# A change to a kernel

A Trainium2 kernel in raw Bass. Each change is traced through the code before it is run; then its result is given, and at the end why.

## The inputs

From the reference program:

~~~python
D_MODEL = 1024
BATCH = 1
SEQ = 256
DEPTH = 2
N_A_LAYERS = max(1, DEPTH // 2)
N_B_LAYERS = DEPTH - N_A_LAYERS
D_RNN = 1536
N_RNN_BLOCKS = 16
RNN_BLOCK = D_RNN // N_RNN_BLOCKS
CONV_WIDTH = 4
RGLRU_C = 8.0
D_FF = -(-8 * D_MODEL // (3 * 256)) * 256
N_HEADS = 16
N_KV_GROUPS = 4
HEADS_PER_GROUP = N_HEADS // N_KV_GROUPS
D_QK = 96
D_V = 64
ROPE_DIMS = D_QK // 4
ROPE_THETA = 500000.0
CMP_BLOCK = 32
CMP_STRIDE = 16
CMP_HIDDEN = 256
SEL_BLOCK = 64
SEL_TOPK = 8
WINDOW = 512
Q_BLOCK = 128
N_BRANCH = 3
EPS = 1e-6
N_MIXERS = 2
N_A = (DEPTH + 1) // N_MIXERS
N_B = DEPTH // N_MIXERS
S5_WIDTH = D_MODEL
S5_GROUP = 16
S5_GROUPS = S5_WIDTH // S5_GROUP
S5_STATE = 64
S5_CHUNK = 128
S5_DT_MIN = 1e-3
S5_DT_MAX = 1e-1
N_HEADS_2 = 8
HEAD_DIM = D_MODEL // N_HEADS_2
ATTN_WIDTH = N_HEADS_2 * HEAD_DIM
MOBA_BLOCK = 256
MOBA_TOPK = 3
ROT_DIM = HEAD_DIM // 4
D_FF_2 = 2816
MACARON_WEIGHT = 0.5
_drawn_inputs = setup_inputs
def setup_inputs(seed=0):
    out = dict(first_inputs(seed))
    for name, value in second_inputs(seed + 1).items():
        if name != "x":
            out[name + "_2"] = value
    return out
def setup_inputs(seed=0):
    import zlib
    import numpy as np
    out = dict(_drawn_inputs(seed))
    spreads = {}
    factors = {'norm_g': 3.683,
     'a_conv_b': 3.6,
     'a_b_ra': 8.0,
     'a_b_ix': 8.0,
     'kv_norm_g': 8.0,
     'cmp_pos_k': 8.0,
     'cmp_pos_v': 3.093,
     'b_gate_bias': 8.0,
     'ffn_norm_2': 3.506,
     'mix_norm_2': 5.904,
     's5_a_re_2': 8.0,
     's5_b_re_2': 2.892,
     's5_b_im_2': 2.913,
     's5_c_re_2': 2.963,
     's5_c_im_2': 2.906,
     'moba_q_norm_2': 8.0,
     'moba_k_norm_2': 8.0}
    for name, (base, spread) in spreads.items():
        noise = np.random.default_rng([zlib.crc32(name.encode()), seed]).standard_normal(out[name].shape)
        drawn = base * np.exp(spread * noise) if base else spread * noise
        out[name] = __import__('jax').numpy.asarray(drawn.astype(out[name].dtype))
    for name, factor in factors.items():
        out[name] = (out[name] * factor).astype(out[name].dtype)
    return out
~~~

## The kernel

This version passes the check below. Parts that the changes do not touch are left out, as marked.

~~~python
from contextlib import ExitStack
import numpy as np
import concourse.bass as bass
import concourse.mybir as mybir
ALU = mybir.AluOpType
ACT = mybir.ActivationFunctionType
AX = mybir.AxisListType
F32 = mybir.dt.float32
F32R = mybir.dt.float32r
I32 = mybir.dt.int32
P = 128
T = 256
D = 1024
KT = D // P
FF = 2816
FT = FF // P
PAIRS = FT // 2
EPS = 1e-6
RT = 12
GT = 3
CONV_AT = (3, 5, 9, 11)
GATES_AT = (7, 10, 13, 16)
DECAYS_AT = (8, 13, 15, 17)
ROOTS_AT = (8, 13, 15, 18)
RECUR_AT = (8, 13, 16)
TAIL = 18
REC_BANKS = (5, 6)
GELU_AT = {19: (0, 1), 20: (2,), 21: (3,), 22: (4,)}
FINISH_AT = (21, 22)
RAW = 4
SPLIT = 4
BODY = 4
FIRST_BANK = {"ffn": 5, "nsa": 5, "moba": 6, "s5": 0}
NH = 16
NG = 4
CB = 32
CS = 16
NC = (T - CB) // CS + 1
NA_CMASK = 3 * T + P
NA_TAB = NA_CMASK + 2 * NC
MO_TAB = 3 * T + P
NA_V_BANKS = ((5, 6), (7, 3))
NA_Q_BANKS = (2, 3, 0, 2, 1, 3)
NA_Q_FREED = {3: 0, 5: 1}
GLU_BANKS = (0, 1, 2, 3, 5, 6, 7, 4)
MO_V_BANKS = ((0, 1), (6, 7), (6, 7), (6, 7))
# ... lines 47 to 70 left out
for _name, _n in (("norm_00", 8), ("norm_01", 8), ("norm_10", 8), ("norm_11", 8), ("kv", 8), ("final", 8),
# ... lines 72 to 74 left out
    VEC[_name] = (sum(n for _, n in VEC.values()), _n)
NVEC = sum(n for _, n in VEC.values())
HALF = {"w8": 8 * P, "w22": 11 * P, "w12": 6 * P}
UNIT_MAX = 2 * HALF["w22"]
def layer_plan():
    return [
# ... lines 81 to 88 left out
        dict(kind="moba", gain="mix_1", scale=1.0),
        dict(kind="ffn", gain="ffn_11", scale=0.5),
    ]
UNITS = {
# ... lines 93 to 96 left out
    "moba": [("w8", 16)],
}
def number_phases(phases):
    units, at = [], {k: 0 for k in HALF}
    hg = extra = 0
    for n, ph in enumerate(phases):
# ... lines 103 to 105 left out
        ph["norm"], ph["hw"] = n, n + extra
# ... lines 107 to 116 left out
    for ph in phases:
# ... lines 118 to 120 left out
def two_blocks(nc, ins, out, phases):
    units = number_phases(phases)
    n_halves = 2 * len(units)
    with ExitStack() as ctx:
# ... lines 125 to 136 left out
        class Region:
            def __init__(self, start, end):
                self.at, self.end = start, end
# ... lines 140 to 178 left out
        bank = [nc.alloc_psum_tensor(f"bank{b}", [P, 512], F32) for b in range(8)]
# ... lines 180 to 183 left out
        half_used = sem("half_used")
# ... lines 185 to 189 left out
        h_half = sem("h_half")
        h_written = sem("h_written")
# ... lines 192 to 211 left out
        for ph in phases:
# ... lines 213 to 221 left out
        def h_count(hw, m):
            return KT * hw + m + 1
# ... lines 224 to 263 left out
        hq = na.sb("hq", [P, 2, KT, T], F32R)
        hq_hi, hq_lo = hq[:, 0], hq[:, 1]
# ... lines 266 to 300 left out
        mo_o = mo.sb("mo_o", [P, 2, KT, T], F32R)
        mo_o_hi, mo_o_lo = mo_o[:, 0], mo_o[:, 1]
# ... lines 303 to 341 left out
        sc_read = sem("sc_read")
# ... lines 343 to 357 left out
        o_made = sem("o_made")
# ... lines 359 to 365 left out
        proj_n, turn_n, sub_n, job_n = {}, {}, {}, {}
        tot = [0, 0, 0, 0]
        for ph in phases:
            for k, table, c in ((0, proj_n, {"nsa": 16, "moba": 8}), (1, turn_n, {"nsa": 8, "moba": 8}),
                                (2, sub_n, {"nsa": 16, "moba": 4}), (3, job_n, {"nsa": 8, "moba": 4})):
# ... lines 371 to 373 left out
        class Attention:
            def __init__(self, kind):
                self.nsa = kind == "nsa"
                self.branches = 2 if self.nsa else 1
                self.jobs = 8 if self.nsa else 4
                self.steps = self.jobs * self.branches
                self.step0, self.job0 = sub_n[kind], job_n[kind]
                self.prob = prob if self.nsa else mo_prob
                self.prob_t = prob_t if self.nsa else mo_prob_t
                tab = na_tab if self.nsa else mo_tab
                self.mask_in, self.mask, self.mask_ident = tab[:, 2 * T:3 * T + P], mask_s[:, 0:T], mask_s[:, T:T + P]
                self.ident = tab[:, 3 * T:3 * T + P]
                self.o_hi, self.o_lo = (hq_hi, hq_lo) if self.nsa else (mo_o_hi, mo_o_lo)
# ... lines 387 to 400 left out
        swap_n = {"nsa": 0, "moba": 12 if "nsa" in sub_n else 0}
# ... lines 402 to 406 left out
        turn_q = {"nsa": 0, "moba": 8 if "nsa" in sub_n else 0}
        tok_n = {}
        for ph in phases:
            if ph["kind"] in ("nsa", "moba"):
# ... lines 411 to 559 left out
        def _(pool):
# ... lines 561 to 581 left out
            def move_weights(ph, slot):
                f = ph["prep"]
                tiles = PREP_TILES[f]
                if slot == 0:
                    pool.wait_ge(half_used, 2 * ph["u0"])
# ... lines 587 to 646 left out
            def load_tables(ph):
                if ph["u0"]:
                    pool.wait_ge(half_used, 2 * ph["u0"])
# ... lines 650 to 655 left out
            class Turns:
                def __init__(self, kind, tab, half_dim, swaps, turn):
                    self.tab, self.half, self.swaps, self.turn = tab, half_dim, swaps, turn
                    self.n_swaps, self.n_turns = swap_n[kind], turn_n[kind]
# ... lines 660 to 690 left out
            def nsa_phase(ph):
# ... lines 692 to 694 left out
                def load_compression(i):
                    pool.wait_ge(half_used, half0 + i)
# ... lines 697 to 714 left out
                pool.wait_ge(half_used, half0 + 15)
# ... lines 716 to 750 left out
            def moba_phase(ph):
# ... lines 752 to 754 left out
                for u in range(8):
                    x = qk_s[:, 2 * u:2 * u + 2, :]
                    items.append((x, x, (q_copied, turn_q["moba"] + u + 1)))
                Turns("moba", mo_tab, 16, mo_swap, mo_turn).run(items)
# ... lines 759 to 763 left out
            def load_parameters(ph):
                pool.wait_ge(half_used, 2 * ph["u0"])
# ... lines 766 to 778 left out
            def s5_phase(ph):
# ... lines 780 to 787 left out
                pool.wait_ge(half_used, 2 * ph["u0"])
# ... lines 789 to 803 left out
            for ph in phases:
# ... lines 805 to 808 left out
                if ph["kind"] == "moba":
# ... lines 810 to 820 left out
                if not ph["last"]:
                    sum_squares(ph["norm"] + 1, lambda m: pool.wait_ge(h_written, h_count(ph["hw"], m)), ph["next"] == "joint",
                                (lambda m: move_weights(ph, PAIRS + m)) if ph["prep"] is not None else None)
        @block.scalar
        def _(act):
            for i in range(2):
                act.dma_start(h[:, 4 * i:4 * i + 4, :], ins["x"][:, 4 * i:4 * i + 4, :]).then_inc(x_in[i], 16)
            def split_hi(half, it=0):
# ... lines 829 to 836 left out
                if half >= SPLIT:
                    act.wait_ge(half_used, half - SPLIT + 1 + 2 * BODY * it)
# ... lines 839 to 861 left out
            def after_tile(ph, m):
                if ph["next"]:
                    act.wait_ge(h_written, h_count(ph["hw"], m))
# ... lines 865 to 869 left out
                if ph["last"]:
                    act.wait_ge(h_written, h_count(ph["hw"], m))
                    act.dma_start(out[:, m, :], h[:, m, :]).then_inc(out_sent, 16)
            def project(ph, half0, per_tile):
                for m in range(KT):
                    for j in range(per_tile):
                        split_hi(half0 + m * per_tile + j + SPLIT)
                    if ph["tables"] and m == 5:
                        s5_table()
                    after_tile(ph, m)
            def ffn_phase(ph):
# ... lines 881 to 907 left out
                project(ph, half0 + 4 * PAIRS, 2)
            def rglru_phase(ph):
# ... lines 910 to 967 left out
                project(ph, half0 + 2 * RT, 2)
# ... lines 969 to 973 left out
            def attention(att, at_step, behind_exps={}):
                def exps(n):
                    job, branch, group, b, keys = att.step(n)
                    act.wait_ge(negmax, att.step0 + n + 1)
                    if n >= 3:
                        act.wait_ge(prob_turned, att.step0 + n - 2)
                    p = att.prob[n % 3]
                    banks = att.score_banks(n, keys)
                    for i in range(4):
                        per = 4 // len(banks)
                        scale = 1.0 if att.nsa else qk_rstd[:, b, 4 * group + i:4 * group + i + 1]
                        act.activation(p[:, i, 0:keys], banks[i // per][:, i % per, :], ACT.Exp, bias=neg_s[n % 2][:, i:i + 1], scale=scale,
                                       accum_out=den_s[n % 2][:, i:i + 1]).then_inc(exp_made, 1)
                def keep(n):
                    job, branch, group, b, keys = att.step(n)
                    act.wait_ge(prob_turned, att.step0 + n + 1)
                    before = n // att.branches - (1 if att.branches == 2 else 2)
                    if before >= 0:
                        act.wait_ge(pv_done, att.job0 + before + 1)
                    for kt in range(b + 1):
                        act.activation(att.prob_t[n % 2][:, kt, :, :], bank[5 + kt][:, :].rearrange("p (i q) -> p i q", i=4),
                                       ACT.Copy).then_inc(prob_kept, 1)
                def hi_of_o(job):
                    group, b = divmod(job, 2)
                    tiles, tokens = att.o_tile(group, b)
                    width = 2 * P if att.nsa else 4 * P
                    act.wait_ge(pv_done, att.job0 + job + 1)
                    act.activation(att.o_hi[:, tiles, tokens], bank[(7, 4)[job % 2]][:, 0:width].rearrange("p (a q) -> p a q", q=P),
                                   ACT.Copy).then_inc(ohi_made, 1)
                for n in range(att.steps + 1):
                    if n < att.steps:
                        exps(n)
                    if n in behind_exps:
                        behind_exps[n]()
                    if n >= 1:
                        keep(n - 1)
                    if n in at_step:
                        at_step[n]()
                    if n >= 2 and (n - 1) % att.branches == att.branches - 1 and (n - 1) // att.branches >= 1:
                        hi_of_o((n - 1) // att.branches - 1)
                hi_of_o(att.jobs - 1)
            def nsa_phase(ph):
# ... lines 1016 to 1032 left out
                def compressed_probs(part):
                    act.wait_ge(pc_turned, part + 1)
                    act.activation(prob_c[:, :, 2 * part:2 * part + 2, :], bank[6][:, :].rearrange("p (b g q) -> p b g q", b=2, g=2),
                                   ACT.Copy).then_inc(pc_kept, 1)
# ... lines 1037 to 1069 left out
                attention(att, {7: lambda: compressed_exps(1)},
                          {1: last_weights, 2: lambda: compressed_probs(0), 3: last_rows, 10: lambda: compressed_probs(1)})
                project(ph, half0 + 28, 1)
            def moba_phase(ph):
                half0 = 2 * ph["u0"]
                att = Attention("moba")
                for j in range(22):
# ... lines 1077 to 1079 left out
                    if j == 1:
                        root(ph["norm"])
                        root_by_token("moba")
# ... lines 1083 to 1097 left out
                attention(att, {}, {1: last_weights})
                project(ph, half0 + 24, 1)
# ... lines 1100 to 1112 left out
            def s5_phase(ph):
# ... lines 1114 to 1125 left out
                def hi_of_g(r):
                    if r == 0:
                        act.wait_ge(half_used, half0 + 8)
# ... lines 1129 to 1156 left out
                for mp in range(4):
                    if mp < 3:
                        split(12 + mp, 13 + mp)
                    act.wait_ge(half_used, half0 + 13 + mp)
# ... lines 1161 to 1167 left out
                project(ph, half0 + 16, 1)
# ... lines 1169 to 1179 left out
            for ph in phases:
# ... lines 1181 to 1186 left out
                elif ph["kind"] == "moba":
# ... lines 1188 to 1192 left out
        def _(dve):
# ... lines 1194 to 1213 left out
            def close_block():
                dve.wait_ge(jrms_made, 1)
                own(dve.reciprocal(joint_rstd[:, :], joint_rstd[:, :]))
                for m in range(KT):
                    dve.scalar_tensor_tensor(h[:, m, :], h[:, m, :], gain("final", m), joint_rstd[:, :],
                                             ALU.mult, ALU.mult).then_inc(h_written, 1)
            halves_added = [0]
            def twice(row):
                return row[:, None, :].broadcast_to([P, 2, T])
            def two(x):
                return x.rearrange("p (a t) -> p a t", a=2)
            def add_to_h(ph, m, psum):
                dve.scalar_tensor_tensor(h[:, m, :], psum[:, T:2 * T], ph["scale"], h[:, m, :], ALU.mult, ALU.add).then_inc(h_half, 1)
                halves_added[0] += 1
                dve.wait_ge(h_half, halves_added[0])
                dve.scalar_tensor_tensor(h[:, m, :], psum[:, 0:T], ph["scale"], h[:, m, :], ALU.mult, ALU.add)\
                   .then_inc(h_written, 1)
            def project(ph, half0, per_tile, banks=(2, 3)):
                for m in range(KT):
                    half = half0 + m * per_tile
                    if per_tile == 2:
                        split_lo(half + SPLIT)
                    dve.wait_ge(half_used, half + per_tile)
                    add_to_h(ph, m, bank[banks[m % 2]])
                    split_lo(half + per_tile - 1 + SPLIT)
                    if ph["next"]:
                        make_hg_lo(ph["next"], ph["next_hg"], m)
                    if ph["prep"] is not None:
                        make_weights(ph, PAIRS + m)
            def make_weights(ph, slot):
                f = ph["prep"]
                tiles = PREP_TILES[f]
                if f == 0:
                    if slot in TURNS_AT:
                        s5_turns(TURNS_AT.index(slot))
                    if slot == COEFS_AT:
                        s5_coefs()
                    if slot == POWERS_AT:
                        in_powers()
                    if slot == OUT_POWERS_AT:
                        out_powers()
                    if slot == ROWS_AT:
# ... lines 1256 to 1312 left out
            def ffn_phase(ph):
                half0 = 2 * ph["u0"]
                pairs0 = PAIRS * ph["f"]
                def pair(p, it=0):
# ... lines 1317 to 1324 left out
                    dve.wait_ge(half_used, half + 2 + 2 * BODY * it)
# ... lines 1326 to 1332 left out
                    dve.wait_ge(half_used, half + 4 + 2 * BODY * it)
# ... lines 1334 to 1356 left out
                project(ph, half0 + 4 * PAIRS, 2)
# ... lines 1358 to 1397 left out
            def rglru_phase(ph):
# ... lines 1399 to 1439 left out
                def keep_y(u):
                    dve.wait_ge(half_used, half0 + RT + 2 * u + 2)
# ... lines 1442 to 1447 left out
                for j in range(TAIL):
# ... lines 1449 to 1453 left out
                    if j < RT and j % 2:
# ... lines 1455 to 1459 left out
                        dve.wait_ge(half_used, half0 + j + 1)
# ... lines 1461 to 1496 left out
                project(ph, half0 + 2 * RT, 2, REC_BANKS)
# ... lines 1498 to 1501 left out
            def attention(att, at_step, behind_maxima={}):
                def maxima(n):
                    job, branch, group, b, keys = att.step(n)
                    dve.wait_ge(scores_done, att.step0 + n + 1)
                    banks = att.score_banks(n, keys)
                    per = 4 // len(banks)
                    several([dve.tensor_reduce(max_s[n % 2][:, per * a:per * a + per], x, AX.X, ALU.max) for a, x in enumerate(banks)])
# ... lines 1509 to 1526 left out
                def lo_of_o(job):
# ... lines 1528 to 1531 left out
                    dve.tensor_tensor(att.o_lo[:, tiles, tokens], bank[(7, 4)[job % 2]][:, 0:width].rearrange("p (a q) -> p a q", q=P),
                                      att.o_hi[:, tiles, tokens].bitcast(F32), ALU.subtract).then_inc(o_made, 1)
                split_jobs = 0
                for n in range(att.steps + 1):
# ... lines 1536 to 1541 left out
                    if n in at_step:
                        at_step[n]()
# ... lines 1544 to 1546 left out
                for job in range(split_jobs, att.jobs):
                    lo_of_o(job)
            def nsa_phase(ph):
# ... lines 1550 to 1571 left out
                def keep_queries(u):
                    dve.wait_ge(half_used, half0 + 16 + 2 * u + 2)
# ... lines 1574 to 1585 left out
                def masked_scores(part):
# ... lines 1587 to 1590 left out
                    for b in range(2):
                        for i in range(2):
                            dve.tensor_tensor(score_c[:, b, heads, 0:NC].rearrange("p (g e i) n -> p e g i n", g=2, e=2)[:, :, :, i, :],
                                              turned_c[:, P * (2 * b + i):P * (2 * b + i) + P].rearrange("p (e g n) -> p e g n", e=2, g=2)[:, :, :, 0:NC],
                                              na_tab[:, NA_CMASK + NC * b:NA_CMASK + NC * b + NC][:, None, None, :].broadcast_to([P, 2, 2, NC]),
                                              ALU.add).then_inc(sc_read, 1)
                def compressed_maxima(part):
                    heads = slice(8 * part, 8 * part + 8)
                    dve.wait_ge(sc_read, 4 * part + 4)
# ... lines 1600 to 1603 left out
                def compressed_probs(part):
                    heads = slice(8 * part, 8 * part + 8)
                    x, den = score_c[:, :, heads, 0:NC], cmp_den[:, :, heads]
                    dve.wait_ge(sc_exp, part + 1)
                    own(dve.tensor_reduce(den, x, AX.X, ALU.add))
                    own(dve.tensor_scalar(den, den, 0.5, None, ALU.max))
                    own(dve.reciprocal(den, den))
                    dve.wait_ge(gates_made, 1)
                    g0 = gates_s[:, :, :].rearrange("p b (h s) -> p b h s", s=3)[:, :, heads, 0]
                    own(dve.tensor_tensor(den, den, g0, ALU.mult))
                    dve.tensor_tensor(x, x, den[:, :, :, None].broadcast_to([P, 2, 8, NC]), ALU.mult).then_inc(pc_made, 1)
                spills_done(dve, len(PREP_TILES[0]))
                own(dve.memset(kc_raw[96:P, 3, :], 0.0))
                for j in range(26):
# ... lines 1618 to 1627 left out
                    if j in (1, 2, 4, 6, 8, 10, 12, 14):
                        dve.wait_ge(half_used, half0 + j + 1)
# ... lines 1630 to 1638 left out
                    if j in (12, 14):
                        dst, banks = (v_sel, v_win)[j // 2 - 6], NA_V_BANKS[j // 2 - 6]
                        for b in range(2):
                            dve.tensor_scalar(dst[:, b, :], bank[banks[b]][:, 0:T], rstd_tok[:, b:b + 1], None, ALU.mult)\
# ... lines 1643 to 1651 left out
                    if j == 15:
                        dve.wait_ge(half_used, half0 + 16)
# ... lines 1654 to 1677 left out
                        dve.wait_ge(pads_zero, 3)
                        for i in range(4):
                            rows = slice(32 * i, 32 * i + 32)
                            dve.tensor_copy(vc_s[rows, :, i, :], bank[6][rows, 0:NG * 64].rearrange("p (g v) -> p g v", g=NG))\
                               .then_inc(cmp_kept, 1)
                    if j in (19, 21, 23):
                        turn_queries((j - 19) // 2, (j - 19) // 2)
                    if j == 25:
                        turn_queries(6, 3)
                def last_weights():
                    for j in (26, 27):
                        split_lo(half0 + j + SPLIT)
                def last_queries():
                    compressed_maxima(0)
                    keep_queries(5)
                    compressed_probs(0)
# ... lines 1694 to 1700 stand in the diff
                    dve.wait_ge(half_used, half0 + 18 + 2 * u)
                    for b in range(2):
                        dve.tensor_scalar(v_s[:, b, T * u:T * u + T], bank[MO_V_BANKS[u][b]][:, 0:T], rstd_tok[:, b:b + 1],
                                          None, ALU.mult).then_inc(proj_read, 1)
                for j in range(22):
                    split_lo(half0 + j + SPLIT)
                    if j == 1:
                        invert(ph["norm"])
                        invert_by_token("moba")
                    if j < 16 and j % 2:
                        u = j // 2
                        dve.wait_ge(half_used, half0 + j + 1)
                        if u >= 2:
                            dve.wait_ge(q_copied, turn_q["moba"] + u - 1)
                        if u == 0:
                            dve.tensor_tensor(qk_f[0][:, 0, :], bank[0][:, 0:T], rstd[:, :], ALU.mult)
                            dve.tensor_tensor(qk_f[0][:, 1, :], bank[FIRST_BANK["moba"]][:, T:2 * T], rstd[:, :], ALU.mult).then_inc(qkf_made, 1)
                        else:
                            dve.tensor_tensor(qk_f[u % 2][:, :, :], two(bank[u % 4][:, :]), twice(rstd), ALU.mult).then_inc(qkf_made, 1)
                    if j == 17:
                        dve.wait_ge(qkrms_made, 1)
                        own(dve.reciprocal(qk_rstd[:, :, :], qk_rms[:, :, :]))
                        dve.tensor_scalar(qk_rstd[:, :, 0:8], qk_rstd[:, :, 0:8], float(P) ** -0.5, None, ALU.mult).then_inc(qkrstd_made, 1)
                    if j >= 16 and j % 2:
                        keep_values((j - 16) // 2)
                    if j == 19:
                        dve.wait_ge(tabs_in, 16 * (2 * ("nsa" in sub_n) + 1))
                        for u in range(4):
                            dve.wait_ge(krs_made, u + 1)
                            dve.wait_ge(turned, turn_n["moba"] + 4 + u + 1)
                            k = qk_s[:, 8 + 2 * u:10 + 2 * u, :]
                            dve.tensor_tensor(k, k, two(bank[MO_KR_BANKS[u]][:, :]), ALU.mult).then_inc(k_scaled, 1)
                def last_weights():
# ... lines 1734 to 1740 stand in the diff
                if part == 0:
                    dve.wait_ge(s5_par_in, 32)
                    exp_tiny(s5_tmp[:, :], log_dt, ST)
                    return
                if part == 1:
                    own(dve.tensor_tensor(s5_turn[:, :], a_re, s5_tmp[:, :], ALU.mult))
                    exp_tiny(s5_mag[:, :], s5_turn[:, :], ST)
                    own(dve.tensor_tensor(s5_turn[:, :], a_im, s5_tmp[:, :], ALU.mult))
                    return
                own(dve.tensor_scalar(s5_den[:, :], s5_turn[:, :], float(1 / (2 * np.pi)), None, ALU.mult))
                own(dve.tensor_scalar(s5_tmp[:, :], s5_den[:, :], magic, magic, ALU.add, ALU.subtract))
                own(dve.tensor_tensor(s5_turn[:, :], s5_den[:, :], s5_tmp[:, :], ALU.subtract))
                own(dve.tensor_scalar(s5_turn_hi[:, :], s5_turn[:, :], magic / 65536, magic / 65536, ALU.add, ALU.subtract))
                own(dve.tensor_tensor(s5_turn_lo[:, :], s5_turn[:, :], s5_turn_hi[:, :], ALU.subtract))
                own(dve.tensor_scalar(s5_tmp[:, :], s5_turn[:, :], -1.0, None, ALU.mult))
                own(dve.tensor_tensor(s5_tmp[:, :], s5_tmp[:, :], s5_turn[:, :], ALU.max))
# ... lines 1757 to 1809 left out
            def s5_phase(ph):
# ... lines 1811 to 1814 left out
                def keep_u(r):
                    dve.wait_ge(half_used, half0 + 2 * r + 2)
# ... lines 1817 to 1884 left out
                project(ph, half0 + 16, 1)
# ... lines 1886 to 1893 left out
            for ph in phases:
# ... lines 1895 to 1900 left out
                elif ph["kind"] == "moba":
# ... lines 1902 to 1905 left out
        def _(pe):
# ... lines 1907 to 1910 left out
            def wide_passes(psum, w_hi_ap, w_lo_ap, x_pair, first, last):
                pe.matmul(psum[:, :].rearrange("p (a t) -> p a t", a=2), w_hi_ap, x_pair, start=first, stop=False)
                return pe.matmul(psum[:, 0:T], w_lo_ap, x_pair[:, 0, :], start=False, stop=last)
            def weights(half, it=0):
                pe.wait_ge(lo_made, half + 1 + 2 * BODY * it)
                return w_hi[half % SPLIT], w_lo[half % SPLIT]
# ... lines 1917 to 1930 left out
            def from_hg(half, psum, it=0, hg=None, cols=P):
                hi, lo = weights(half, it)
                for k in range(KT):
                    if hg is not None:
                        pe.wait_ge(hg_made, KT * hg + k + 1)
                    last = three_passes(psum, hi[:, k * cols:(k + 1) * cols], lo[:, k * cols:(k + 1) * cols],
                                        hg_hi[:, k, :], hg_lo[:, k, :], k == 0, k == KT - 1)
                last.then_inc(half_used, 1)
            def two_from_hg(half, psums, hg, cols=P):
                sides = [(weights(half + c), psums[c]) for c in range(2)]
                def tile(c, k):
                    (hi, lo), psum = sides[c]
                    return three_passes(psum, hi[:, k * cols:(k + 1) * cols], lo[:, k * cols:(k + 1) * cols],
# ... lines 1944 to 1950 left out
                for c in range(2):
                    tile(c, KT - 1).then_inc(half_used, 1)
            def project(ph, half0, halves, per_half, x, ready):
                for m in range(KT):
                    if m >= 2:
                        pe.wait_ge(h_written, h_count(ph["hw"], m - 2))
                    k = 0
                    for j in range(halves):
                        hi, lo = weights(half0 + m * halves + j)
                        for q in range(per_half):
                            if m == 0:
                                ready(k)
                            last = wide_passes(bank[2 + m % 2], hi[:, q * P:(q + 1) * P], lo[:, q * P:(q + 1) * P],
                                               x[:, :, k, :], k == 0, k == halves * per_half - 1)
                            k += 1
                        last.then_inc(half_used, 1)
            def ffn_phase(ph):
# ... lines 1968 to 1993 left out
                def down(m, it=0):
                    if m >= 2:
                        pe.wait_ge(h_written, h_count(ph["hw"], m - 2) + 2 * it)
                    for j in range(2):
                        half = half1 + 2 * m + j
                        pe.wait_ge(lo_made, half + 1 + 4 * it)
                        hi, lo = w_hi[half % SPLIT], w_lo[half % SPLIT]
                        for q in range(FT // 2):
# ... lines 2002 to 2004 left out
                            last = wide_passes(bank[2 + m % 2], hi[:, q * P:(q + 1) * P], lo[:, q * P:(q + 1) * P],
                                               hid[:, :, k * T:(k + 1) * T], k == 0, k == FT - 1)
                        last.then_inc(half_used, 1)
# ... lines 2008 to 2036 left out
            def rglru_phase(ph):
# ... lines 2038 to 2053 left out
                def project_recurrence(ph, half0):
                    def part(m, ks, used=0):
                        for k in ks:
                            hi, lo = weights(half0 + 2 * m + k // 6)
                            w = slice(k % 6 * P, k % 6 * P + P)
                            if m == 0:
                                pe.wait_ge(rec_made, k // GT + 1)
                            last = wide_passes(bank[REC_BANKS[m % 2]], hi[:, w], lo[:, w], rec[:, :, k, :], k == 0, k == RT - 1)
                        if used:
                            last.then_inc(half_used, used)
# ... lines 2064 to 2069 left out
                    for m in range(2, KT):
                        pe.wait_ge(h_written, h_count(ph["hw"], m - 2))
# ... lines 2072 to 2085 left out
                project_recurrence(ph, half0 + 2 * RT)
            def mean_square_by_token(norm):
                pe.wait_ge(sumsq_made, norm)
                pe.matmul(bank[NORM_BANK][:, 0:T], ones_d[:, :], sumsq[:, :], start=True, stop=True)
                for b in range(2):
                    last = pe.matmul(bank[NORM_BANK][:, T + b:T + b + 1], sumsq[:, P * b:P * b + P], ones_d[:, 0:1], start=True, stop=True)
                last.then_inc(ms_made, 1)
            def token_major(half, side, psum):
                hi, lo = weights(half)
                for b in range(2):
                    t = slice(P * b, P * b + P)
                    for q in range(KT // 2):
                        k = side * (KT // 2) + q
                        w = slice(q * T, (q + 1) * T)
                        out_ap = psum[b][:, 0:T]
                        pe.matmul(out_ap, hg_hi[:, k, t], hi[:, w], start=k == 0, stop=False)
# ... lines 2102 to 2108 stand in the diff
                    if n >= 2:
                        pe.wait_ge(exp_made, 4 * (att.step0 + n - 1))
                    banks = att.score_banks(n, keys)
                    per = 4 // len(banks)
                    for a, x in enumerate(banks):
                        pe.matmul(x, att.mask_ident, att.mask[:, T - keys:T][:, None, :].broadcast_to([P, per, keys]), start=True, stop=False)
                        for i in range(per):
                            q, k = score(branch, 4 * group + per * a + i, b)
                            last = pe.matmul(x[:, i, :], q, k[:, 0:keys], start=False, stop=i == per - 1)
                    last.then_inc(scores_done, 1)
                def turn(n):
                    job, branch, group, b, keys = att.step(n)
                    pe.wait_ge(prob_made, att.step0 + n + 1)
                    if n >= 1:
                        pe.wait_ge(prob_kept, kept_at(att, n))
                    for kt in range(b + 1):
# ... lines 2125 to 2127 left out
                def outputs(job):
                    group, b = divmod(job, 2)
                    pe.wait_ge(prob_kept, kept_at(att, (job + 1) * att.branches))
                    if job >= 2:
                        pe.wait_ge(o_made, att.job0 + job - 1)
                    psum = bank[(7, 4)[job % 2]]
                    pv(psum, group, b).then_inc(pv_done, 1)
                def kept_at(att, n):
                    return kept0[0] + sum(att.step(x)[3] + 1 for x in range(n))
                scores(0)
                scores(1)
                if after_scores:
                    after_scores()
                for n in range(att.steps):
                    job = n // att.branches
                    if n + 2 < att.steps:
                        scores(n + 2)
                    if n in at_step:
                        at_step[n]()
# ... lines 2147 to 2152 stand in the diff
            def nsa_phase(ph):
                half0 = 2 * ph["u0"]
                base = proj_n["nsa"]
                two_from_hg(half0, [bank[0][:, 0:T], bank[FIRST_BANK["nsa"]][:, T:2 * T]], ph["hg"])
                mean_square_by_token(ph["norm"])
                for j, b, c in ((2, 1, 0), (3, 2, 0), (4, 2, 1), (5, 3, 0), (6, 3, 1), (7, 0, 0), (8, 0, 1), (9, 1, 0), (10, 1, 1)):
                    if j in (7, 9):
                        pe.wait_ge(proj_read, base + 1 + (j == 9))
                    from_hg(half0 + j, bank[b][:, c * T:(c + 1) * T])
                for j in range(11, 15):
                    if j == 13:
                        pe.wait_ge(proj_read, base + 4)
                    token_major(half0 + j, (j - 11) % 2, [bank[i] for i in NA_V_BANKS[(j - 11) // 2]])
                pe.wait_ge(hq_made, KT)
                hi, lo = weights(half0 + 15)
                for k in range(KT):
                    last = three_passes(bank[4][0:48, 0:T], hi[:, 48 * k:48 * k + 48], lo[:, 48 * k:48 * k + 48],
                                        hq_hi[:, k, :], hq_lo[:, k, :], k == 0, k == KT - 1)
                last.then_inc(half_used, 1)
# ... lines 2172 to 2181 left out
                for i in range(4):
                    pe.wait_ge(cmp_in[i // 2], 64)
                    for q in range(4):
                        keys = key_product(i, q)
                        values = value_product(i, q)
                    keys.then_inc(cmp_used, 1)
                    values.then_inc(cmp_used, 1)
# ... lines 2189 to 2210 left out
                def compressed_turn(part):
                    pe.wait_ge(sc_rows_kept, 2 * part + 2)
                    for b in range(2):
                        for i in range(2):
                            last = pe.transpose(bank[(5, 4)[part]][:, P * (2 * b + i):P * (2 * b + i) + P], sc_rows[part][i][:, P * b:P * b + P],
                                                na_tab[:, 3 * T:3 * T + P])
                    last.then_inc(sc_done, 1)
                def compressed_probs(part):
                    pe.wait_ge(pc_made, part + 1)
                    if part:
                        pe.wait_ge(prob_kept, 12)
                    for b in range(2):
                        for a in range(2):
                            g = 2 * part + a
                            last = pe.transpose(bank[6][:, P * (2 * b + a):P * (2 * b + a) + P],
                                                score_c[:, b, 4 * g:4 * g + 4, :].rearrange("p h n -> p (h n)"), na_tab[:, 3 * T:3 * T + P])
                    last.then_inc(pc_turned, 1)
                def query_half(j):
# ... lines 2229 to 2233 left out
                    hi, lo = weights(half0 + j)
                    for k in range(KT):
                        last = three_passes(bank[NA_Q_BANKS[u]][:, j % 2 * T:(j % 2 + 1) * T], hi[:, P * k:P * k + P], lo[:, P * k:P * k + P],
                                            hq_hi[:, k, :], hq_lo[:, k, :], k == 0, k == KT - 1)
                    last.then_inc(half_used, 1)
# ... lines 2239 to 2264 left out
                def score(branch, hd, b):
                    return qr_s[0:96, query_slot(hd), P * b:P * b + P], kk_s[0:96, key_slot(branch, hd // 4), :]
                def pv(psum, group, b):
                    for i in (0, 2):
                        cols = slice(64 * i, 64 * i + P)
                        pe.matmul(psum[:, cols], vc_s[:, group, i:i + 2, :].rearrange("p i v -> p (i v)"), prob_c[:, b, group, :],
                                  start=True, stop=False)
                        for branch in range(2):
                            v = (v_sel, v_win)[branch]
                            for kt in range(b + 1):
                                for e in range(2):
                                    last = pe.matmul(psum[64 * e:64 * e + 64, cols], v[:, kt, 64 * group:64 * group + 64],
                                                     att.prob_t[branch][:, kt, i + e, :], start=False, stop=branch == 1 and kt == b)
                    return last
                def step_waits(n):
                    group = att.step(n)[2]
                    pe.wait_ge(q_turned, 4)
                    pe.wait_ge(turned, turn_n["nsa"] + (4 if group < 2 else 8))
# ... lines 2283 to 2288 stand in the diff
                def kept_compressed(part):
                    pe.wait_ge(pc_kept, part + 1)
                def rows_and_kept():
                    compressed_rows(1)
# ... lines 2293 to 2301 stand in the diff
                    pe.wait_ge(qksq_made, u + 1)
                    for c in range(2):
                        for b in range(2):
                            n = 16 * b + 2 * u + c
                            last = pe.matmul(bank[5][:, n:n + 1], qk_sq[u % 2][:, c, P * b:P * b + P], ones_d[:, 0:1], start=True, stop=True)
                    last.then_inc(qkms_made, 1)
                two_from_hg(half0, [bank[0][:, 0:T], bank[FIRST_BANK["moba"]][:, T:2 * T]], ph["hg"])
                mean_square_by_token(ph["norm"])
                for j in range(2, 16):
                    u = j // 2
                    if j % 2 == 0 and u >= 4:
                        pe.wait_ge(qkf_made, u - 3)
                    from_hg(half0 + j, bank[u % 4][:, j % 2 * T:(j % 2 + 1) * T])
                    if j % 2 and u >= 1:
                        mean_of_heads(u - 1)
                att = Attention("moba")
                def values(u):
                    if u >= 2:
                        pe.wait_ge(proj_read, proj_n["moba"] + 2 * u)
                    for c in range(2):
                        token_major(half0 + 16 + 2 * u + c, c, [bank[i] for i in MO_V_BANKS[u]])
                        if u == c == 0:
                            mean_of_heads(7)
                def key_scales():
                    pe.wait_ge(tabs_in, 16 * (2 * ("nsa" in sub_n) + 1))
                    pe.wait_ge(qkrstd_made, 1)
                    pe.wait_ge(tok_rms_made, tok_n["moba"] + 1)
# ... lines 2329 to 2334 left out
                pe.wait_ge(qkf_made, 6)
                values(0)
                values(1)
                pe.wait_ge(qkf_made, 8)
                key_scales()
                values(2)
                def score(branch, hd, b):
                    return qk_s[:, hd, P * b:P * b + P], qk_s[:, 8 + hd, :]
                def pv(psum, group, b):
                    job = 2 * group + b
                    for i in range(4):
                        hd = 4 * group + i
                        for kt in range(b + 1):
                            last = pe.matmul(psum[:, P * i:P * i + P], v_s[:, kt, P * hd:P * hd + P], att.prob_t[job % 2][:, kt, i, :],
                                             start=kt == 0, stop=kt == b)
                    return last
# ... lines 2351 to 2363 stand in the diff
                    pe.wait_ge(u4_made, r + 1)
                    if r >= 2:
                        pe.wait_ge(z_read, 4 * (r - 1))
                    for kt in (2 * r, 2 * r + 1):
                        pe.wait_ge(ba_in[kt % 3], 16 * (kt // 3 + 1))
                        for q in range(4):
                            at = slice(CH * (4 * (kt % 2) + q), CH * (4 * (kt % 2) + q) + CH)
                            for part in range(2):
                                last = pe.matmul(z_banks(r)[part][:, at], ba_slot[kt % 3][:, part, q, :], u4_s[:, kt, q, :],
                                                 start=True, stop=True)
                        last.then_inc(ba_used, 1)
                def rows_of(q):
                    return s5_ident[:, 32 * q:32 * q + 32]
                def turn_inputs(r):
                    pe.wait_ge(u_made, r + 1)
                    if r >= 2:
# ... lines 2380 to 2411 left out
                def gate_products(i, columns):
                    side, mp = divmod(i, 4)
                    hi, lo = weights(half0 + 8 + i)
                    for mm in columns:
# ... lines 2416 to 2421 left out
                        for kk in range(4):
# ... lines 2423 to 2426 left out
                            last = three_passes(bank[GLU_BANKS[m]][:, 0:T], hi[:, w], lo[:, w], hg_hi[:, k, :], hg_lo[:, k, :],
                                                k == 0, k == KT - 1)
                    if columns[-1] == 1:
                        last.then_inc(half_used, 1)
# ... lines 2431 to 2466 left out
                project(ph, half0 + 16, 1, 8, glu,
                        lambda k: pe.wait_ge(outlo_made, k // 2 + 1))
            for ph in phases:
# ... lines 2470 to 2475 left out
                elif ph["kind"] == "moba":
# ... lines 2477 to 2494 left out
        part = w[:, 4 * 96 * g:4 * 96 * (g + 1)]
# ... lines 2496 to 2538 left out
def compression_halves(w_k, w_v):
# ... lines 2540 to 2542 left out
    values = [w_v[:, 4 * i:4 * i + 4].reshape(P, 4 * T) for i in range(4)]
    return np.stack([half for pair in zip(keys, values) for half in pair] + keys[4:])
# ... lines 2545 to 2624 left out
~~~

## The check

Each version is built for the chip and then run in the instruction-level simulator with its race detector on. The run must end, and the outputs must be finite and agree with the reference within bounds. A version can fail by a data race, a semaphore race, a deadlock, NaN or inf, wrong values, a read of memory that it has not written, or a refusal by the build. The simulator fills memory that was never written with NaN and refuses most reads of bytes that still belong to an earlier tile.

## Change 1, to the kernel above

~~~diff
--- before.py
+++ after.py
@@ -1694,7 +1694,7 @@
                 attention(Attention("nsa"), {1: last_queries, 2: last_weights,
                                              4: lambda: masked_scores(1), 6: lambda: compressed_maxima(1), 8: lambda: compressed_probs(1)},
                           {1: lambda: masked_scores(0)})
-                project(ph, half0 + 28, 1)
+                project(ph, half0 + 28, 1, (0, 1))
             def moba_phase(ph):
                 half0 = 2 * ph["u0"]
                 def keep_values(u):
@@ -1734,7 +1734,7 @@
                     for j in range(22, 24):
                         split_lo(half0 + j + SPLIT)
                 attention(Attention("moba"), {1: lambda: keep_values(3), 3: last_weights})
-                project(ph, half0 + 24, 1)
+                project(ph, half0 + 24, 1, (0, 1))
             def s5_turns(part):
                 a_re, a_im, log_dt = (s5_in[:, ST * i:ST * i + ST] for i in range(3))
                 magic = 12582912.0
@@ -2102,7 +2102,23 @@
                         pe.matmul(out_ap, hg_lo[:, k, t], hi[:, w], start=False, stop=False)
                         last = pe.matmul(out_ap, hg_hi[:, k, t], lo[:, w], start=False, stop=k == KT - 1)
                 last.then_inc(half_used, 1)
-            def attention(att, score, pv, step_waits, after_scores, at_step):
+            class Outward:
+                def __init__(self, ph, half0, x, per_group, jobs):
+                    self.ph, self.half0, self.x, self.per_group, self.jobs = ph, half0, x, per_group, jobs
+                def part(self, m, ks):
+                    hi, lo = weights(self.half0 + m)
+                    for k in ks:
+                        if m == 0:
+                            pe.wait_ge(o_made, self.jobs + 2 * (k // self.per_group) + 2)
+                        last = wide_passes(bank[m % 2], hi[:, k * P:(k + 1) * P], lo[:, k * P:(k + 1) * P],
+                                           self.x[:, :, k, :], k == 0, k == KT - 1)
+                    if k == KT - 1:
+                        last.then_inc(half_used, 1)
+                def rest(self):
+                    for m in range(2, KT):
+                        pe.wait_ge(h_written, h_count(self.ph["hw"], m - 2))
+                        self.part(m, range(KT))
+            def attention(att, score, pv, step_waits, after_scores, at_step, behind_turns):
                 def scores(n):
                     job, branch, group, b, keys = att.step(n)
                     step_waits(n)
@@ -2147,6 +2163,8 @@
                     if n % att.branches == 0 and job >= 1:
                         outputs(job - 1)
                     turn(n)
+                    if n in behind_turns:
+                        behind_turns[n]()
                 outputs(att.jobs - 1)
                 kept0[0] = kept_at(att, att.steps)
             kept0 = [0]
@@ -2283,6 +2301,10 @@
                     if n < 4:
                         pe.wait_ge(mask_kept, 1)
                         pe.wait_ge(proj_read, base + 13 + n)
+                outward = Outward(ph, half0 + 28, hq, 2, job_n["nsa"])
+                def first_tiles():
+                    outward.part(0, range(4, 6))
+                    outward.part(1, range(2))
                 def last_queries():
                     compressed_turn(0)
                     query_half(27)
@@ -2293,9 +2315,12 @@
                     kept_compressed(0)
                 attention(att, score, pv, step_waits, last_queries,
                           {0: lambda: pe.wait_ge(sc_read, 4), 1: lambda: compressed_probs(0),
-                           2: rows_and_kept, 3: lambda: compressed_turn(1), 4: lambda: pe.wait_ge(sc_read, 8), 9: lambda: compressed_probs(1), 10: lambda: kept_compressed(1)})
-                project(ph, half0 + 28, 1, 8, hq,
-                        lambda k: pe.wait_ge(o_made, job_n["nsa"] + 2 * (k // 2) + 2))
+                           2: rows_and_kept, 3: lambda: compressed_turn(1), 4: lambda: pe.wait_ge(sc_read, 8), 9: lambda: compressed_probs(1), 10: lambda: kept_compressed(1)},
+                          {14: lambda: outward.part(0, range(4)), 15: first_tiles})
+                outward.part(1, range(2, 6))
+                outward.part(0, range(6, 8))
+                outward.part(1, range(6, 8))
+                outward.rest()
             def moba_phase(ph):
                 half0 = 2 * ph["u0"]
                 def mean_of_heads(u):
@@ -2351,13 +2376,17 @@
                 def step_waits(n):
                     pe.wait_ge(k_scaled, 2 * att.step(n)[2] + 2)
                     pe.wait_ge(mask_kept, 1 + ("nsa" in sub_n))
+                outward = Outward(ph, half0 + 24, mo_o, 4, job_n["moba"])
                 def all_keys():
                     pe.wait_ge(k_scaled, 4)
                 def all_values():
                     pe.wait_ge(proj_read, proj_n["moba"] + 8)
-                attention(att, score, pv, step_waits, lambda: values(3), {0: all_keys, 1: all_values})
-                project(ph, half0 + 24, 1, 8, mo_o,
-                        lambda k: pe.wait_ge(o_made, job_n["moba"] + 2 * (k // 4) + 2))
+                attention(att, score, pv, step_waits, lambda: values(3), {0: all_keys, 1: all_values},
+                          {3: lambda: outward.part(0, range(4))})
+                outward.part(1, range(4))
+                outward.part(0, range(4, 8))
+                outward.part(1, range(4, 8))
+                outward.rest()
             def s5_phase(ph):
                 half0 = 2 * ph["u0"]
                 def chunk_inputs(r):
~~~

### Trace

1. The hunks in order.
- DVE nsa and moba `project` calls gain `(0, 1)`, so `add_to_h` reads banks 0 and 1 instead of 2 and 3.
- PE gains `Outward`: matmuls into `bank[m % 2]`, waits on `lo_made`, `o_made` and `h_written`, increments of `half_used`.
- `attention` gains `behind_turns`, run after `turn(n)`.
- nsa: `outward` over `hq` at halves half0+28 onward. Tile 0, k 0..3, goes behind turn 14, and tile 0 k 4..5 plus tile 1 k 0..1 behind turn 15. The remainder follows attention.
- moba: the same over `mo_o` at half0+24. Tile 0, k 0..3, goes behind turn 3.

2. Does the reader use the writer's bank? PE writes `bank[m % 2]`, and DVE reads `bank[banks[m % 2]]` with `(0, 1)`. Both use bank 0 for m=0, 2, 4, 6 and bank 1 for m=1, 3, 5, 7. This closes.

3. Are k tiles and increments complete? In nsa, tile 0 gets 0..3, 4..5, 6..7 and tile 1 gets 0..1, 2..5, 6..7. In moba each gets 0..3 and 4..7. `start` is at k=0 and `stop` at k=7, once each. `half_used` rises only when a part ends at `k == KT - 1`, tile 0 before tile 1, then once per tile in `rest`. That is eight increments in order, matching `dve.wait_ge(half_used, half + per_tile)`.

4. Does interleaving break accumulation? Tiles 0 and 1 sit in different banks, and `outputs(7)` writes `(7, 4)[1]`, bank 4. The Trainium skill's PSUM page says a `first_mm` clears bits only in its own bank's written quadrants. The partial sum of bank 0 survives. Within a tile the first pass covers all 512 columns, so the second pass, into columns 0:T, accumulates.

5. Are operands ready? nsa k=3 waits for job_n+4, k=5 for job_n+6, k=7 for job_n+8. `part(1, ...)` has no `o_made` wait, but each of its k ranges comes after tile 0's same k on the same queue. moba waits for +2 at k 0..3 and +4 at k 4..7. This closes.

6. Are weights resident early enough? nsa DVE splits j+4 for j up to 25, hence up to half 29, and `last_weights` adds 30 and 31 at step 2. moba's loop reaches 25 and step 3 adds 26 and 27. Early parts need 28 and 29, or 24. Their slots are held until `half_used` rises, because ACT waits for `half - SPLIT + 1`.

7. Can the early `o_made` waits hang? At n=14 PE has issued `outputs(6)`, which already waited for `job0 + 5`; the new wait wants +4. Behind turn 15 it wants +6, the value that `outputs(7)` waits for next. ACT runs `hi_of_o(5)` at n=14, on pv 5 issued at n=12. In moba, behind turn 3, it wants +2, as `outputs(3)` does next; ACT runs `hi_of_o(1)` at n=3. The body of DVE's loop around `lo_of_o` is partly left out, but the waits add nothing stronger than the following old wait. No cycle appears.

8. Does the early bank 0 write hit live scores? `score_banks` is left out. Scores run two steps ahead, gated on the exps of two steps back, which implies two sets. `turn(14)` waits for `prob_made` of step 14, behind that step's exps. If even steps own banks 0 and 1, bank 0 is free while step 15 sits in 2 and 3. The other assignment would race; the printed lines do not settle it. In moba the part follows turn 3, when every score has been consumed.

9. What about tiles 2 to 7? `rest` waits for `h_written` of m-2 before reusing a bank. `h_written` is attached to the second read in `add_to_h`, and the first read is waited for through `h_half`. This closes.

10. What orders the next phase's first write of bank 0? The last reader of bank 0 is now DVE `add_to_h` for m=6, and bank 1's is m=7. On PE, the last wait in `rest` is `h_written` for m-2=5. PE therefore leaves the phase with no wait for the reads of m=6 or m=7. Before the change those reads were in banks 2 and 3.

11. The next phase after moba is `dict(kind="ffn", gain="ffn_11", scale=0.5)`. Its opening PE lines are left out. `FIRST_BANK` gives 5 for ffn, and both visible PE uses of that table pair it with bank 0: `[bank[0][:, 0:T], bank[FIRST_BANK[...]][:, T:2 * T]]`. Thus ffn very probably opens in bank 0, though this is an inference.

12. Would the `lo_made` waits supply the order? The two opening halves are half0+32 and half0+33 for moba. DVE's project with `per_tile` 1 executes `split_lo(half + 4)` after each add: m=4 makes half0+32 and m=5 makes half0+33. Both waits can pass before DVE reads bank 0 for m=6. In rglru's project, `per_tile` 2, m=6 splits +16 before the add and +17 after it, so its opening wait does cover the read of bank 5. The attention phases lack that cover.

13. Would `hg_made` supply it? `from_hg` waits for `KT * hg + k + 1`, so k=0 needs only h tile 0; the k loop of `two_from_hg` is partly left out. If it waits the same way, the first matmul into bank 0 follows only tile 0's data. The in-order PE queue places it after tile 7's matmuls, which say nothing of DVE having read tile 6. A later k=6 wait would come after bank 0 was overwritten.

14. The consequence is a PE write in bank 0 concurrent with a DVE read of the same bank and quadrants. The Trainium skill's PSUM page calls that a `PSUM_COLLISION`, whatever the columns. The same exit exists after nsa, whose following phase is in left-out lines.

15. Weighing: counts, accumulation flags, operands and deadlock close. The early score-bank reuse is plausible. The exposed place is the phase exit: `project` moved to banks 0 and 1 while `FIRST_BANK` and the bank 0 opening stayed. If ffn opens in bank 0, nothing printed orders it after tile 6's read. The forecast is a data race on PSUM bank 0, with uncertainty from ffn's left-out opening.

Verdict before the run: it fails with a data race (chance of passing: 40 in 100).

### Result

The version failed with a data race.

~~~text
PsumBankConflict: PSUM bank conflict (core 0): DVE READ(bank0) and the earlier PE WRITE(bank0) both use PSUM bank 0, partitions 0-31, and nothing orders them: the earlier instruction is PE instruction #3473 and engine DVE is only synchronized with PE instructions through #3454.
Prior Instruction I-11131 :  PE Matmult out=[dt.float32@bank0_set:[[512, 128], [1, 256]]] in=[dt.float32r@hg_hi_50_set:[[2048, 128], [1, 256]], dt.float32r@w_lo0_61_set:[[1408, 128], [1, 128]]] start_tensor_calc=False stop_tensor_calc=False tile_size=(128, 128) tile_position=(0, 0) 
Current Instruction I-5360 : DVE TensorScalarPtr wait:S[half_used]>=135 out=[dt.float32@h_49_set+1536:[[2048, 128], [1, 256]]] in=[dt.float32@bank0_set+256:[[512, 128], [1, 256]], 1, dt.float32@h_49_set+1536:[[2048, 128], [1, 256]]] op0=AluOpType.mult reverse0=False op1=AluOpType.add reverse1=False apply_transpose=False is_tensor_scalar_addr=False is_scalar_tensor_tensor=True is_tensor_tensor_scan=False negate_second_output=False  update:S[h_half]++1
~~~

## Trying a fix

Step 10, with 13 and 14: `h_49_set+1536` is tile 6 of `add_to_h`, reading bank 0 at columns 256 up; PE #3473 is the next phase's `hg_hi` matmul there, DVE knowing PE through #3454. Tiles 2 to 7 need banks 2 and 3 again; moba has the same exit.

~~~diff
--- before.py
+++ after.py
@@ -44,4 +44,5 @@
 NA_Q_FREED = {3: 0, 5: 1}
 GLU_BANKS = (0, 1, 2, 3, 5, 6, 7, 4)
+OUT_BANKS = (0, 1, 2, 3, 2, 3, 2, 3)
 MO_V_BANKS = ((0, 1), (6, 7), (6, 7), (6, 7))
 MO_KR_BANKS = (2, 3, 5, 4)
@@ -1235,5 +1236,5 @@
                         split_lo(half + SPLIT)
                     dve.wait_ge(half_used, half + per_tile)
-                    add_to_h(ph, m, bank[banks[m % 2]])
+                    add_to_h(ph, m, bank[banks[m % len(banks)]])
                     split_lo(half + per_tile - 1 + SPLIT)
                     if ph["next"]:
@@ -1695,5 +1696,5 @@
                                              4: lambda: masked_scores(1), 6: lambda: compressed_maxima(1), 8: lambda: compressed_probs(1)},
                           {1: lambda: masked_scores(0)})
-                project(ph, half0 + 28, 1, (0, 1))
+                project(ph, half0 + 28, 1, OUT_BANKS)
             def moba_phase(ph):
                 half0 = 2 * ph["u0"]
@@ -1735,5 +1736,5 @@
                         split_lo(half0 + j + SPLIT)
                 attention(Attention("moba"), {1: lambda: keep_values(3), 3: last_weights})
-                project(ph, half0 + 24, 1, (0, 1))
+                project(ph, half0 + 24, 1, OUT_BANKS)
             def s5_turns(part):
                 a_re, a_im, log_dt = (s5_in[:, ST * i:ST * i + ST] for i in range(3))
@@ -2111,5 +2112,5 @@
                         if m == 0:
                             pe.wait_ge(o_made, self.jobs + 2 * (k // self.per_group) + 2)
-                        last = wide_passes(bank[m % 2], hi[:, k * P:(k + 1) * P], lo[:, k * P:(k + 1) * P],
+                        last = wide_passes(bank[OUT_BANKS[m]], hi[:, k * P:(k + 1) * P], lo[:, k * P:(k + 1) * P],
                                            self.x[:, :, k, :], k == 0, k == KT - 1)
                     if k == KT - 1:
~~~

Tiles 0 and 1 stay early in banks 0 and 1, and `rest` waits for both reads before tiles 2 and 3. Tiles 6 and 7 end in banks 2 and 3, as before the change. Tile 2 enters bank 2 only after the last `turn`, which waits for the final `prob_made`, so scores there are consumed. No count changes. The remaining risk is moba's early part, which the stopped run may not have reached. Chance of passing: 88 in 100.

The patched version passed the check.

The pass confirms that with tiles 2 to 7 in banks 2 and 3 the exit is ordered, and moba's early part raises no fault; the patched version was not run on a chip. It cures the fault and keeps the early tiles. "Tiles 2 to 7 need banks 2 and 3 again" is too strong: only tiles 6 and 7 have reads that `rest` does not wait for, and waits for those two after `rest` would also supply the order. In the try, "there" can mean bank 0 only: by the message PE #3473 writes columns 0 to 255, not the columns from 256 up that DVE reads, and the conflict goes by bank. `rest` keeps waits before tiles 2 and 3 that their new banks do not need.

## Why change 1 failed

The rule comes from the message and the Trainium skill's PSUM page: two engines on one bank and quadrant at once raise `PSUM_COLLISION`, so a semaphore has to order DVE's last read before PE's next write. Before change 1 the exit was safe because tiles 6 and 7 used banks 2 and 3. On a chip, DVE's read could return wrong data if the accesses overlap (not run).

The trace in hindsight. The forecast was right. Step 10 decided it, and steps 12 and 13 removed the other waits that might have ordered the read. Steps 11 and 13 rested on left-out lines; the message confirms a bank 0 opening that is not ordered after DVE's read of tile 6. Step 11 followed moba's exit, while the awaited count likely names nsa's, which step 14 also listed. Step 8 left open whether the early bank 0 write meets live scores: the patched version keeps those early parts and passes, so the simulator reports no such race. Step 7's doubt about a hang is settled the same way.

To carry over. When work moves to other PSUM banks, find the accesses of one engine that the other has not yet waited for when the phase ends, and check that something orders the other's next access to the same bank and quadrant after them. A wait on tile m-2 inside the loop does not cover the last two tiles at the exit.
